# A change to a kernel

A Trainium2 kernel in Tile. Each change is traced through the code before it is run; then its result is given, and at the end why.

## The inputs

From the reference program:

~~~python
D_MODEL = 1024
BATCH = 1
SEQ = 512
DEPTH = 2
SSM_GROUP = 16
N_GROUPS = D_MODEL // SSM_GROUP
SSM_STATE = 64
N_HEADS = 16
HEAD_DIM = D_MODEL // N_HEADS
ATTN_DIM = N_HEADS * HEAD_DIM
D_FF = 4 * D_MODEL
Q_BLOCK = 128
N_A_LAYERS = DEPTH // 2
N_B_LAYERS = DEPTH - N_A_LAYERS
RMS_EPS = 1e-6
DT_MIN = 1e-3
DT_MAX = 1e-1
DEPTH_2 = 1
MEM_LEN = 256
DIFF_HEADS = 8
DIFF_HEAD_DIM = 64
DIFF_V_DIM = 2 * DIFF_HEAD_DIM
DIFF_QK_WIDTH = DIFF_HEADS * 2 * DIFF_HEAD_DIM
DIFF_WIDTH = DIFF_HEADS * DIFF_V_DIM
CONV_WIDTH = D_MODEL
CONV_K = 3
MEM_HEADS = 4
MEM_HEAD_DIM = 256
MEM_WIDTH = MEM_HEADS * MEM_HEAD_DIM
N_BRANCH = 3
D_FF_2 = 4 * D_MODEL
NORM_EPS = 1e-6
MASK_VALUE = -1e30
SPLIT_SIZES = (DIFF_QK_WIDTH, DIFF_QK_WIDTH, DIFF_WIDTH, 3 * CONV_WIDTH, MEM_WIDTH, N_BRANCH * D_MODEL)
SPLIT_POINTS = tuple(int(v) for v in np.cumsum(SPLIT_SIZES)[:-1])
PROJ_WIDTH = int(sum(SPLIT_SIZES))
_drawn_inputs = setup_inputs
def setup_inputs(seed=0):
    out = dict(first_inputs(seed))
    for name, value in second_inputs(seed + 1).items():
        if name != "x":
            out[name + "_2"] = value
    return out
def setup_inputs(seed=0):
    import zlib
    import numpy as np
    out = dict(_drawn_inputs(seed))
    spreads = {}
    factors = {'ssm_a_re': 64.0,
     'norm_mem_g_2': 8.0,
     'q_norm_g_2': 6.577,
     'k_norm_g_2': 6.163,
     'lam_k1_2': 2.997,
     'lam_q2_2': 24.141,
     'lam_k2_2': 64.0,
     'subln_g_2': 11.855,
     'mq_norm_g_2': 8.0,
     'mk_norm_g_2': 8.0,
     'norm_mlp_g_2': 3.802}
    for name, (base, spread) in spreads.items():
        noise = np.random.default_rng([zlib.crc32(name.encode()), seed]).standard_normal(out[name].shape)
        drawn = base * np.exp(spread * noise) if base else spread * noise
        out[name] = __import__('jax').numpy.asarray(drawn.astype(out[name].dtype))
    for name, factor in factors.items():
        out[name] = (out[name] * factor).astype(out[name].dtype)
    return out
~~~

## The kernel

This version passes the check below. Parts that the changes do not touch are left out, as marked.

~~~python
import math
from contextlib import ExitStack
import numpy as np
import concourse.bass as bass
import concourse.tile as tile
from concourse import mybir
F32 = mybir.dt.float32
F32R = mybir.dt.float32r
I32 = mybir.dt.int32
AF = mybir.ActivationFunctionType
ALU = mybir.AluOpType
AX = mybir.AxisListType
P = 128
S = 512
# ... lines 15 to 18 left out
MAGIC = 12582912.0
LAM_INIT = 0.8 - 0.6 * math.exp(-0.3 * 0)
AHEAD = 2
UBUFS = 10
SQ = (0, 1, 2, 3)
WH = (3, 5, 7)
WO = (4, 6, 8)
NT = (1, 2, 3, 5, 7)
# ... lines 27 to 32 stand in the diff
WB = 16
ME = ("PE", "Activation")
TB = 75 - WB
WE = {"1": 1, "2": 0, "3": 1, "4": 1, "a11": 0, "s1": 0, "a12": 0, "s2": 0, "a22": 0, "s4": 0, "s3": 0}
PAIRED = (0, 4, 1, 5, 2, 6, 3, 7)
EM = 0
VX = (0, 0)
DF = (1,)
WL = (1, 1)
FILL = (9, 0, 2, 0, 1, 1, 0, 0, 2, 3, 0, 1, 1, 0, 1, 1, 0, 0, 0, 0, 2, 0, 1, 1, 0, 0, 0, 0, 0, 1, 0, 0, 2, 0, 1, 1, 0, 0, 1, 0, 0, 0, 0, 0, 6, 0, 2, 2, 0, 2, 6, 5, 1, 3)
MULT, ADD, SUB, MAX, MIN = ALU.mult, ALU.add, ALU.subtract, ALU.max, ALU.min
C_MSK, C_SH, C_SF, C_LT, C_HM, C_END = 0, 128, 176, 224, 230, 246
GAINS = ("mlp0", "mlp1", "kv", "mix1", "fin", "mix2", "mlp2", "mem")
G_OFF = {n: 8 * i for i, n in enumerate(GAINS)}
O_QN, O_KN, O_SUB, O_MQ, O_MK, O_BG, O_CW, O_BF, O_END = 64, 65, 66, 67, 69, 71, 95, 119, 120
# ... lines 48 to 72 left out
def layout(**a):
# ... lines 74 to 80 left out
    o["xT"] = c(x.T.reshape(8, P, S).transpose(1, 0, 2))
    o["xU"] = c(x.reshape(64, 8, 64, 16)[:, ::-1].transpose(1, 3, 2, 0).reshape(P, 64, 64))
    o["memT"] = c(f("mem_2")[0].T.reshape(8, P, M).transpose(1, 0, 2))
    def pair(v):
        return v.reshape((32, 2, 64) + v.shape[2:]).transpose(
            (1, 2, 0) + tuple(range(3, 1 + v.ndim))).reshape((P, 32) + v.shape[2:])
    pa = np.empty((P, 3, 32), np.float32)
    pa[:, 0] = pair(np.broadcast_to(f("ssm_log_dt")[0][:, None], (64, 64)))
    pa[:, 1] = pair(f("ssm_a_re")[0])
    pa[:, 2] = pair(f("ssm_a_im")[0])
    o["spA"] = pa
    o["spB"] = np.stack([pair(f("ssm_b_re")[0]), pair(f("ssm_b_im")[0])], axis=1)
    o["spC"] = np.stack([pair(f("ssm_c_re")[0].transpose(0, 2, 1)),
                         pair(f("ssm_c_im")[0].transpose(0, 2, 1))], axis=1)
# ... lines 95 to 101 left out
    pc = np.zeros((P, O_END), np.float32)
    for n, v in zip(GAINS, (f("mlp_norm")[0], f("mlp_norm")[1], f("kv_norm"), f("mix_norm")[1], f("final_norm"),
                            f("norm_mix_g_2")[0], f("norm_mlp_g_2")[0], f("norm_mem_g_2")[0])):
        pc[:, G_OFF[n]:G_OFF[n] + 8] = col(v)
    pc[:, O_QN] = np.tile(f("q_norm_g_2")[0], 2)
    pc[:, O_KN] = np.tile(f("k_norm_g_2")[0], 2)
    pc[:, O_SUB] = f("subln_g_2")[0]
    pc[:, O_MQ:O_MQ + 2] = col(f("mq_norm_g_2")[0])
    pc[:, O_MK:O_MK + 2] = col(f("mk_norm_g_2")[0])
    pc[:, O_BG:O_BG + 24] = col(f("b_gate_2")[0])
    for i in range(3):
        pc[:, O_CW + 8 * i:O_CW + 8 * i + 8] = col(f("conv_w_2")[0][i])
    pc[:, O_BF] = np.tile(f("b_f"), 8)
    o["pcol"] = pc
# ... lines 116 to 120 left out
    def mov(w):
        return c(w.reshape(4, 2, P, 2, S).transpose(3, 0, 2, 1, 4))
    wg = f("ssm_w_glu")[0].reshape(4, 8, 2, 16, 2 * D).transpose(0, 2, 1, 3, 4).reshape(D, 2 * D)
    o["glu"] = stat(wg)
    for l in range(2):
        o[f"w1_{l}"] = stat(f("mlp_w1")[l])
        o[f"w2_{l}"] = stat(f("mlp_w2")[l])
# ... lines 128 to 141 left out
    o["wao"] = stat(f("w_attn_o_2")[0])
    o["wco"] = stat(f("w_conv_o_2")[0])
    o["wmo"] = stat(f("w_mem_o_2")[0])
    o["woo"] = stat(f("w_o_2")[0])
    return o
class Ctx:
# ... lines 148 to 151 left out
        self.wp = self.pool(self.es, "wp", 2)
        self.sm = self.pool(self.es, "sm", 2)
        self.zp = self.pool(self.es, "zp", 16)
# ... lines 155 to 159 left out
    def pool(self, es, n, b, **k):
        return es.enter_context(self.tc.tile_pool(name=n, bufs=b, **k))
# ... lines 162 to 164 left out
    def nm(self, s):
        self.n += 1
        return f"{s}_{self.n}"
    def t(self, s="t", dt=F32):
        return self.tp.tile([P, S], dt, tag="t", name=self.nm(s), bufs=TB - UBUFS)
    def u(self, s="u", dt=F32):
        return self.tp.tile([P, S], dt, tag="u", name=self.nm(s), bufs=UBUFS)
    def x(self, s, dt=F32R):
        return self.zp.tile([P, S], dt, tag="z", name=self.nm(s))
    def ps(self, s="ps"):
        return self.pa.tile([P, S], F32, tag="at", name=self.nm(s))
    def psum(self, bufs, banks=0):
        self.pe_.close()
        self.pa = self.pool(self.pe_, "pa", bufs, space=bass.MemoryType.PSUM, reuse_waits="tile")
        if banks:
            t = [self.pa.tile([P, S], F32, tag=f"bank{i}", name=self.nm("bank"), bufs=1) for i in range(5)]
            self.bank = [(t[2 * i], t[2 * i + 1], t[4][:, 256 * i:256 * i + 256]) for i in range(2)]
    def acc(self, s="acc"):
        return self.pm.tile([P, S], F32, tag="acc", name=self.nm(s))
    def macc(self, s="macc"):
        return self.pq.tile([P, S], F32, tag="mem", name=self.nm(s))
    def load_consts(self):
# ... lines 187 to 193 left out
        self.pc = self.cp.tile([P, O_END], F32, name="pcol")
        self.cr = self.cp.tile([P, 256 + C_LT - C_SH], F32R, name="cstr")
        self.ident_r, self.mask_r, self.sel = self.cr[:, 0:128], self.cr[:, 128:256], self.cr[:, 256:]
    def load_more(self):
        nc = self.nc
        nc.sync.dma_start(self.cst, self.a["cst"])
        nc.scalar.copy(self.ident_r, self.ident)
        nc.scalar.copy(self.mask_r, self.cst[:, C_MSK:C_MSK + 128])
        nc.scalar.copy(self.sel, self.cst[:, C_SH:C_LT])
    def gain(self, n):
        return self.pc[:, G_OFF[n]:G_OFF[n] + 8]
# ... lines 205 to 225 left out
        k, r, acc, xc, sc = mk("ek"), mk("er"), mk("ea"), mk("ex"), mk("es", I32)
# ... lines 227 to 235 left out
        v.scalar_tensor_tensor(out, acc, 1.0, sc.bitcast(F32), ADD, MULT)
    def hilo(self, src, hi, lo):
        self.nc.scalar.copy(hi, src)
        self.nc.vector.tensor_tensor(lo, src, hi.bitcast(F32), SUB)
    def raw(self, ap):
        w = self.wp.tile([P, 8, 128], F32, tag="wraw", name=self.nm("wraw"), bufs=4)
        self.nc.sync.dma_start(w.rearrange("p a b -> p (a b)"), ap.rearrange("p a b -> p (a b)"))
# ... lines 243 to 252 stand in the diff
        o.append(("wf", (0, 0), "kv"))
        v("wv", 1, "kv")
        for m in range(8):
            o.append(("wk", (m, 0), "kv"))
            o.append(("wq", (m, 0), "mix1"))
        o.extend(("wo", (m, 0), None) for m in range(8))
        mlp(1)
        v("wvd", 0, None)
        v("wvd", 1, None)
        win = lambda m: o.append(("win", (m, 0), None))
        proj = [2 * b + i % 2 + 8 * (i // 2) for b in range(4) for i in range(4)] + [56 + m for m in range(8)]
        for n in range(24):
            win(proj[n])
# ... lines 266 to 285 stand in the diff
                for b, y in ((1, 4), (2, 5)):
                    if i >= b and o[i - b][2] == PAIR and (b == 1 or o[i - 1][2] != PAIR):
                        d = y
                self.steps.append((t - d, i, lambda i=i, name=name, idx=idx, x=x: self.parts(i, name, idx, x)))
                t += 4
        self.steps.sort(key=lambda x: x[0])
        self.steps.reverse()
    def parts(self, i, name, idx, gain):
        ap = self.a[name][idx]
        w = self.raw(ap)
        if gain is not None:
            sh = list(ap.shape)
            o = sh[1] * idx[1]
# ... lines 299 to 303 left out
    def narrow(self, w, e):
        hi, lo = (self.hp.tile([P, S], F32R, tag="w", name=self.nm(n), bufs=WB) for n in ("whi", "wlo"))
        x, y = (t.rearrange("p (a b) -> p a b", b=128) for t in (hi, lo))
        self.nc.scalar.copy(x, w)
        e.tensor_tensor(y, w, x.bitcast(F32), SUB)
        return hi, lo
    def combine(self, i, name, idx):
        v, g_ = self.nc.vector, self.nc.gpsimd
        r, q = {}, {}
# ... lines 313 to 321 stand in the diff
                self.nc.scalar.copy(hi, q[key])
                W[n].tensor_tensor(lo, q[key], hi.bitcast(F32), SUB)
            return do
        def sub(n, out, x, y, op=SUB):
            def do():
                if out not in q:
                    q[out] = self.u("ws")
                W[n].tensor_tensor(q[out], q[x], q[y], op)
            return do
        W = {n: (v, g_)[x] for n, x in WE.items()}
        return (load, sub("1", "t", (2, 1), (2, 2), ADD), parts("a11", (1, 1)), parts("s1", "t"), parts("a12", (1, 2)),
                sub("2", "t", "t", (1, 1)), parts("s2", "t"), sub("4", (1, 2), (1, 2), "t"), parts("a22", (2, 2)),
                sub("3", (2, 1), (2, 1), (1, 1)), parts("s4", (1, 2)), parts("s3", (2, 1)))
    def supply(self, t):
        self.now = max(self.now, t)
        while self.steps and self.steps[-1][0] <= self.now:
            self.steps.pop()[2]()
    def weights(self, key):
        assert self.order[self.used] == key, (self.order[self.used], key)
        self.supply(self.at[self.used])
        self.used += 1
        return self.ready.pop(self.used - 1) if key[2] != PAIR else self.ready[self.used - 1]
    def later(self, n, fn):
        self.due.append([n, fn])
    def tick(self):
        now = []
        for d in self.due:
            d[0] -= 1
            if d[0] <= 0:
                now.append(d)
        self.due = [d for d in self.due if d[0] > 0]
        for d in now:
            d[1]()
    def flush(self):
        while self.due:
            self.tick()
    def group(self, name, idx, xs, fold=None, p=None):
        p, run = self.begin(name, idx, xs, fold, p)
        run(0, 8 * len(idx))
        return p
    def begin(self, name, idx, xs, fold=None, p=None):
        pe = self.nc.tensor
        self.tick()
        p = self.acc() if p is None else p
        last = 8 * len(idx) - 1
        w = {}
        def run(k0, k1):
            for i in range(k0, k1):
                if i // 8 not in w:
                    w[i // 8] = self.weights((name, idx[i // 8], fold))
                hi, lo = w[i // 8]
                k = i % 8
                if k and k % 2 == 0:
                    self.supply(self.now + 1)
                xh, xl = xs[0][i], xs[1][i]
                c = slice(128 * (k % 4), 128 * (k % 4) + 128)
                wh, wl = hi[k // 4][:, c], lo[k // 4][:, c]
                pe.matmul(p, wh, xh, start=i == 0, stop=False)
                pe.matmul(p, wh, xl, start=False, stop=False)
                pe.matmul(p, wl, xh, start=False, stop=i == last)
        return p, run
    def tokens(self, name, xs, half, fold=None, each=None):
        pe = self.nc.tensor
        acc = [self.ps("acv") for _ in range(4)]
        for kp in range(4):
            self.tick()
            hi, lo = self.weights((name, (half, kp), fold))
            for kk in range(2):
                k = 2 * kp + kk
                wh, wl = hi[kk], lo[kk]
                for t in range(4):
                    tk = slice(128 * t, 128 * t + 128)
                    xh, xl = xs[0][k][:, tk], xs[1][k][:, tk]
                    pe.matmul(acc[t], xh, wh, start=k == 0, stop=False)
                    pe.matmul(acc[t], xh, wl, start=False, stop=False)
                    pe.matmul(acc[t], xl, wh, start=False, stop=k == 7)
# ... lines 398 to 403 stand in the diff
        acc = [self.u("ssum") for _ in sums]
        sq = [self.u("sq") for _ in range(4)] if sums else None
        for m in range(8):
            a, b = self.x("xh"), self.x("xl")
            if g is None:
                self.hilo(h[m], a, b)
            else:
                s_.activation(a, h[m], AF.Copy, scale=g[:, m:m + 1])
                v.scalar_tensor_tensor(b, h[m], g[:, m:m + 1], a.bitcast(F32), MULT, SUB)
            hi.append(a)
            lo.append(b)
            for i, (f, e) in enumerate(sums):
                q = sq[(len(sums) * m + i) % 4] if m else acc[i]
                s_.activation(q, h[m], AF.Square, scale=1.0 if f is None else f[:, m:m + 1])
                if m:
                    e.tensor_tensor(acc[i], acc[i], q, ADD)
        return (hi, lo), acc
    def halves(self, x, e):
        hi, lo = self.t("sh", F32R), self.t("sl", F32R)
        self.nc.scalar.copy(hi, x)
        e.tensor_tensor(lo, x, hi.bitcast(F32), SUB)
        return hi, lo
    def colsum(self, acc):
        p = self.ps("csum")
        for t in range(4):
            for i, x in enumerate(acc):
# ... lines 430 to 432 left out
    def allsum(self, acc):
        p = self.ps("rbp")
        for i, x in enumerate(acc):
# ... lines 436 to 449 left out
    def bcast(self, dg, name="rb"):
        p = self.allsum(dg)
        rb = self.t(name)
        self.nc.scalar.copy(rb, p)
# ... lines 454 to 459 left out
    def glu(self, x, zs):
        v, s_ = self.nc.vector, self.nc.scalar
        for m in range(8):
            early = self.ps if m < 2 else self.acc
            pg = self.group("glu", [(8 + m, 0)], zs, p=early())
            th = self.t("th")
            s_.activation(th, pg, AF.Tanh, scale=0.5)
            pv = self.group("glu", [(m, 0)], zs, p=early())
            v.scalar_tensor_tensor(th, th, 1.0, pv, ADD, MULT)
            v.scalar_tensor_tensor(x[m], th, 0.5, x[m], MULT, ADD)
        return x
    def mlp(self, h, n, out=None):
        v, s_, g_, pe = self.nc.vector, self.nc.scalar, self.nc.gpsimd, self.nc.tensor
        xs, (sq,) = self.split(h, self.gain(f"mlp{n}"), ((None, EM and g_ or v),))
        R, F, B, wait = {}, {}, {}, []
        L, H = slice(0, 256), slice(256, 512)
        def n0():
            R["q"] = self.halves(sq, g_)
        def n1():
            R["d"] = self.diag(self.rcol(self.colsum(R["q"])))
        def n2():
            R["b"] = self.bcast(R["d"])
            while wait:
                hidden(*wait.pop(0))
        for i, f in zip(NM, (n0, n1, n2)):
            self.later(i, f)
        def cut(src, n, k, o):
            if (n, k) not in B:
                B[n, k] = self.t(n, F32R), self.t(n, F32R)
            a, b = (x[:, 256 * o:256 * o + 256] for x in B[n, k])
            s_.copy(a, src)
            v.tensor_tensor(b, src, a.bitcast(F32), SUB)
            return a, b
        def hidden(src, k, half):
            e = self.t("e")
            v.scalar_tensor_tensor(e, src, 0.0, R["b"], MAX, MULT)
            s_.activation(e, e, AF.Square)
            if not half:
                t = self.u("t1")
                F[k] = e, t
                B[11, k] = cut(e[:, L], "b1t", k, 0)
                v.tensor_tensor(t[:, L], e[:, H], e[:, L], SUB)
                B["t1", k] = cut(t[:, L], "b1t", k, 1)
                return
            e1, t = F.pop(k)
            x, y = self.t("b2", F32R), self.t("b2", F32R)
            self.hilo(e, x, y)
            B[21, k], B[22, k] = (x[:, L], y[:, L]), (x[:, H], y[:, H])
            z = self.u("t2")
            v.tensor_tensor(z[:, L], e[:, H], t[:, L], SUB)
            v.tensor_tensor(z[:, H], e[:, L], z[:, L], SUB)
            x, y = self.t("t24", F32R), self.t("t24", F32R)
            self.hilo(z, x, y)
# ... lines 513 to 538 stand in the diff
                for m in PAIRED:
                    p = self.group(f"w1_{n}", [(8 * c + m, 0)], xs)
                    if "b" in R:
                        hidden(p, m % 4, m // 4)
                    else:
                        u = self.t("u")
# ... lines 545 to 551 stand in the diff
    def scores(self, pairs, s):
        pe = self.nc.tensor
        X, Y, Z = self.bank[s]
        out = [Y[:, 0:128], Z, Y[:, 128:512], X]
        for qb in (1, 3, 0, 2):
            L = 128 * (qb + 1)
            for i, (l, r) in enumerate(pairs):
                pe.matmul(out[qb], l[:, 128 * qb:128 * qb + 128], r[:, 0:L], start=i == 0, stop=False,
                          skip_group_check=True)
            pe.matmul(out[qb][:, L - 128:L], self.ident_r, self.mask_r, start=False, stop=True,
                      skip_group_check=True)
        return out
    def softmax(self, sc, scale=None):
        v, s_ = self.nc.vector, self.nc.scalar
        X, Y, Z = (self.t(n) for n in ("px", "py", "pz"))
        o = [Y[:, 0:128], Z[:, 0:256], Y[:, 128:512], X]
        nm, su, rs = self.small("nm"), self.small("su"), self.small("rs")
        nm2 = nm if scale is None else self.small("nm2")
        for qs in ((1,), (3, 0, 2)) if scale is not None else ((1,), (3,), (0,), (2,)):
            for qb in qs:
                v.tensor_reduce(nm[:, qb:qb + 1], sc[qb], AX.X, MAX, negate=True)
            if scale is not None:
                c = slice(1, 2) if len(qs) == 1 else slice(0, 4)
                v.tensor_tensor(nm2[:, c], nm[:, c], scale[:, c], MULT)
            for qb in qs:
                c = slice(qb, qb + 1)
                s_.activation(o[qb], sc[qb], AF.Exp, bias=nm2[:, c], scale=1.0 if scale is None else scale[:, c],
# ... lines 579 to 581 left out
    def transposed(self, pr, s, z=None):
        pe = self.nc.tensor
        X, Y, Z = self.bank[s]
        Z = Z if z is None else z
        o = [X, Y[:, 0:384], Z, Y[:, 384:512]]
# ... lines 587 to 591 left out
        for p, w in ((X, 512), (Y, 512), (Z, 256)):
            a, b = (self.t(n, F32R)[:, :w] for n in ("ph", "pl"))
            self.hilo(p, a, b)
            hl.append((a, b))
        return [hl[0], tuple(x[:, 0:384] for x in hl[1]), hl[2], tuple(x[:, 384:512] for x in hl[1])]
    def pv(self, o, pt, vh, vl):
        pe = self.nc.tensor
        for kb in range(4):
            ah, al = pt[kb]
            d = o[:, 128 * kb:512]
            pe.matmul(d, vh[kb], ah, start=kb == 0, stop=False, skip_group_check=True)
            pe.matmul(d, vh[kb], al, start=False, stop=False, skip_group_check=True)
            pe.matmul(d, vl[kb], ah, start=False, stop=kb == 3, skip_group_check=True)
    def normed(self, h, rb, g=None):
        v, xs = self.nc.vector, ([], [])
        def each(kp):
            for m in (2 * kp, 2 * kp + 1):
# ... lines 609 to 613 left out
                make = self.x if kp < 3 else lambda s: self.t(s, F32R)
                x, y = make("nh"), make("nl")
                self.hilo(n, x, y)
                xs[0].append(x)
                xs[1].append(y)
        return xs, each
    def token_parts(self, acc, rc):
        v, s_ = self.nc.vector, self.nc.scalar
        vh, vl = [], []
        for t in range(4):
            a, b = self.t("vh", F32R), self.t("vl", F32R)
            s_.activation(a, acc[t], AF.Copy, scale=rc[:, t:t + 1])
# ... lines 626 to 629 left out
    def head_parts(self, acc, rc):
        v, s_ = self.nc.vector, self.nc.scalar
        out = []
        for t in range(4):
            out.append([])
            for i in range(2):
                w = self.t("vhl", F32R)
                hi, lo = (w.rearrange("p (h x d) -> p h x d", x=2, d=64)[:, :, x] for x in range(2))
                src = acc[t][:, 256 * i:256 * i + 256].rearrange("p (h d) -> p h d", d=64)
                s_.activation(hi, src, AF.Copy, scale=rc[:, t:t + 1])
                v.scalar_tensor_tensor(lo, src, rc[:, t:t + 1], hi.bitcast(F32), MULT, SUB)
                out[t].append(w)
        return out
    def pv2(self, o, pt, vs):
        pe = self.nc.tensor
        for kb in range(4):
            ah, al = pt[kb]
            c = slice(128 * kb, 512)
            pe.matmul(o[:, c], vs[kb], ah, start=kb == 0, stop=False, skip_group_check=True)
            pe.matmul(o[0:64, c], vs[kb][:, 0:64], al, start=False, stop=kb == 3, skip_group_check=True)
    def fox(self, h):
        nc, v, s_, g_, pe = self.nc, self.nc.vector, self.nc.scalar, self.nc.gpsimd, self.nc.tensor
        a = self.a
        xs, (sq,) = self.split(h, None, ((None, v),))
# ... lines 654 to 668 left out
        acc = self.tokens("wv", xs, 0, "kv")
# ... lines 670 to 678 left out
        s_.activation(f1, f1, AF.Exp, scale=-1.0)
        s_.activation(f1, f1, AF.Ln, bias=self.ones[:, 0:1])
# ... lines 681 to 685 left out
        L, R = self.t("L"), self.t("R")
# ... lines 687 to 729 left out
        oh, ol, part = [], [], []
# ... lines 731 to 746 left out
        fill = lambda: next(more, None)
# ... lines 748 to 757 left out
        with self.tc.manual_schedule(engines={mybir.EngineType.PE}):
            sf = head(0)
            for n in range(16):
# ... lines 761 to 772 left out
                pv, lo = self.ps("pv"), self.t("olo")
# ... lines 774 to 796 left out
    def square_parts(self, z, fast=False):
        g_ = self.nc.gpsimd
        q, hi, lo = self.t("sq"), self.t("qh", F32R), self.t("ql", F32R)
# ... lines 800 to 806 left out
    def rms(self, qs, half, width, put, back=True, when=WH):
# ... lines 808 to 810 left out
        R = {}
# ... lines 812 to 848 left out
    def ssm(self, es):
        nc, tc, a = self.nc, self.tc, self.a
        v, g_, s_, pe = nc.vector, nc.gpsimd, nc.scalar, nc.tensor
# ... lines 852 to 854 left out
        s2 = self.pool(es, "s2", 2)
# ... lines 856 to 870 left out
        def fill():
            for _ in range(next(fills)):
                next(mem, None)
# ... lines 874 to 893 left out
        ldt, are, aim = pa[:, 0], pa[:, 1], pa[:, 2]
        T = sp.tile([P, 8, 256], F32, name="tt")
        hr, hi = (sp.tile([P, 8, 128], F32, name=f"hb{j}") for j in range(2))
# ... lines 897 to 930 left out
        for _ in range(2):
# ... lines 932 to 968 left out
        nr, den, t1, t2 = small("nr", 32), small("den", 32), small("t1", 32), small("t2", 32)
        be = sp.tile([P, 2, 32], F32, name="be")
# ... lines 971 to 983 left out
        for w in (1, 2, 4):
            br, bi = lr[:, w:w + 1].to_broadcast([P, w, 32]), li[:, w:w + 1].to_broadcast([P, w, 32])
# ... lines 986 to 1009 left out
        tl, th = (er[:, 0], tlm, ep[:, 0]), (er[:, 1], ei[:, 1], ep[:, 1])
        zh, zl = [], []
        st = [{} for _ in range(4)]
        def tw(n, b=1):
            return s2.tile([P, 8, 64], F32, name=self.nm(n), tag=n, bufs=b)
# ... lines 1015 to 1031 left out
        def scale(Q):
# ... lines 1033 to 1143 left out
        def gelu(Q):
            y = st[Q]["y"]
            zt = [s2.tile([P, S], F32, name=self.nm("zt"), tag="zt") for _ in range(2)]
            for hf in range(2):
# ... lines 1148 to 1150 left out
                for g2 in range(2):
                    src = p.rearrange("p (j g c) -> p j g c", g=2, c=64)[:, :, g2]
# ... lines 1153 to 1161 left out
        with tc.manual_schedule(engines={mybir.EngineType.DVE, mybir.EngineType.Pool}):
            inputs(0)
            outputs(0)
            c3, s3 = (t.rearrange("p (l g) -> p l g", g=32)[:, 1:3].unsqueeze(3) for t in (cs, sn))
# ... lines 1166 to 1216 left out
    def mem_kv(self):
        nc, v, s_, g_, pe, a = self.nc, self.nc.vector, self.nc.scalar, self.nc.gpsimd, self.nc.tensor, self.a
        self.mkd = self.dp.tile([4, P, S], F32, name="mkd")
        self.mvd = self.dp.tile([4, P, S], F32, name="mvd")
        mt, first = [], None
        for i in range(4):
# ... lines 1223 to 1225 left out
            first = first or self.raw(a["wmk"][0, 0])
# ... lines 1227 to 1251 left out
        for h in range(4):
            z = tmp("mz")
            for j in range(2):
                w = first or self.raw(a["wmk"][2 * h + j, 0])
                first = None
# ... lines 1257 to 1279 left out
        hi, lo = [], []
# ... lines 1281 to 1295 left out
                wl = self.wp.tile([P, 8, 128], F32R, tag="wraw", name=self.nm("wmvl"), bufs=4).rearrange("p a b -> p (a b)")
# ... lines 1297 to 1312 left out
    def second(self, h):
        nc, v, s_, g_, pe, a = self.nc, self.nc.vector, self.nc.scalar, self.nc.gpsimd, self.nc.tensor, self.a
        pc, cst = self.pc, self.cst
# ... lines 1316 to 1319 left out
        xs, (sq1, sq2) = self.split(h, gg, ((None, v), (gf, g_)))
# ... lines 1321 to 1329 left out
        sc_ = self.cp.tile([P, 4 + 24], F32, name="scaled")
# ... lines 1331 to 1367 left out
        acc = self.tokens("wvd", xs, 0)
        vh, vl = self.token_parts(acc, rc)
        xn, each = self.normed(h, lambda: N["b"], gg)
        acc = self.tokens("wvd", xs, 1, None, each)
# ... lines 1372 to 1374 left out
        xs = xn
# ... lines 1376 to 1380 left out
        def steps(run):
# ... lines 1382 to 1419 left out
        ths = {}
        def gate(br, m):
            p, run = self.begin("win", [(56 + 8 * br + m, 0)], xs)
            yield from steps(run)
            th = self.t("th")
            s_.activation(th, p, AF.Tanh, scale=0.5, bias=sc_[:, 4 + 8 * br + m:5 + 8 * br + m])
            ths[br, m] = th
            yield
        zm, zq, mq = [], [], []
        def mqueries(m):
            p, run = self.begin("win", [(48 + m, 0)], xs)
            yield from steps(run)
            z, q = self.t("zm"), self.t("zmq")
            s_.copy(z, p)
# ... lines 1434 to 1437 left out
            if m % 2:
                g_.tensor_tensor(q, q, zq[m - 1], ADD)
                x, y = self.t("qh", F32R), self.t("ql", F32R)
                s_.copy(x, q)
                g_.tensor_tensor(y, q, x.bitcast(F32), SUB)
                mq.append((x, y))
        def fillers():
            for n in range(9, 16):
                yield from project(n)
            for m in range(8):
                yield from gate(0, m)
# ... lines 1449 to 1451 left out
        def fill(n):
            for _ in range(n):
                next(more, None)
# ... lines 1455 to 1459 left out
        oraw, osq, oh, ol = [], [], [], []
        self.rest = WL[1] and g_ or v
        with self.tc.manual_schedule(engines={mybir.EngineType.PE}):
            for n in range(9):
                list(project(n))
# ... lines 1465 to 1468 left out
            fill(4)
            two = softmaxed(0, 1, scored(0, 1))
            for hd in range(8):
                fill(4)
                if hd < 7:
                    sc = scored(hd + 1, 0)
                (o0, r0), (o1, r1_) = one, two
# ... lines 1476 to 1479 left out
                fill(DF[0])
                pt = self.transposed(o0, 1, self.ps("pz")[:, 0:256])
                if hd < 7:
                    one = softmaxed(hd + 1, 0, sc)
                fill(3 - DF[0])
                if hd < 6:
                    prepare(hd + 2)
                fill(1)
                cs = slice(128 * (hd % 4), 128 * (hd % 4) + 128)
                o = self.ps("pv")
                self.pv(o, pt, [t[:, cs] for t in vh], [t[:, cs] for t in vl])
                r = self.t("oraw")
                s_.copy(r, o)
                oraw.append(r)
                if hd < 7:
                    sc = scored(hd + 1, 1)
                    two = softmaxed(hd + 1, 1, sc)
# ... lines 1497 to 1500 left out
                if hd == 3:
                    vh, vl = ([self.t(n, F32R) for _ in range(4)] for n in ("vh", "vl"))
                    for i, t in enumerate(vh + vl):
# ... lines 1504 to 1510 left out
        g_.memset(mkr, 0.0)
        y, q = (self.sm.tile([P, 2, 4], F32, name=self.nm(n), tag=n) for n in ("mny", "mnq"))
        self.newton(mkr[:, :, 0:4], mks, y, q)
        while len(zm) < 8:
            fill(1)
            if len(zm) in (3, 6) and len(oh) < 4 * (len(zm) // 3):
                for hd in range(len(oh), len(oh) + 4):
                    p = self.rbc(N["o", hd // 4], hd % 4, True)
                    v.scalar_tensor_tensor(oraw[hd], oraw[hd], sc_[:, 1:2], p, MULT, MULT)
                    x, y = self.t("oh", F32R), self.t("ol", F32R)
                    self.hilo(oraw[hd], x, y)
                    oh.append(x)
                    ol.append(y)
# ... lines 1524 to 1542 stand in the diff
            nc.sync.dma_start(t, self.mvd[i])
            x, y = self.t("vmh", F32R), self.t("vml", F32R)
            self.hilo(t, x, y)
            vmh.append(x)
            vml.append(y)
        mqk = {}
        def mprepare(hd):
            kr = self.t("mkr")
            nc.sync.dma_start(kr, self.mkd[hd])
            p = self.rbc(N["mk"], hd, True, M)
            for j in range(2):
                z = kr[:, M * j:M * j + M]
                v.scalar_tensor_tensor(z, z, pc[:, O_MK + j:O_MK + j + 1], p, MULT, MULT)
            kh, kl = self.t("mkh", F32R), self.t("mkl", F32R)
            self.hilo(kr, kh, kl)
            q = []
            for j in range(2):
                x, y = self.t("mqh", F32R), self.t("mql", F32R)
                g = sc_[:, 2 + j:3 + j]
                s_.activation(x, zm[2 * hd + j], AF.Copy, scale=g)
# ... lines 1563 to 1597 stand in the diff
            pts = []
            for i in range(2):
                p = self.ps("msc")
                for u in range(2):
                    qb = 2 * i + u
                    o = p[:, M * u:M * u + M]
                    n = 0
                    for j in range(2):
                        tq = slice(128 * qb, 128 * qb + 128)
                        jk = slice(M * j, M * j + M)
                        for l, r in ((q[j][0], kh), (q[j][0], kl), (q[j][1], kh)):
                            pe.matmul(o, l[:, tq], r[:, jk], start=n == 0, stop=n == 5, skip_group_check=True)
                            n += 1
                v.tensor_reduce(nm[:, 2 * i:2 * i + 2], p.rearrange("p (u m) -> p u m", m=M), AX.X, MAX, negate=True)
                rq = N["mq"][:, :, hd]
                v.tensor_tensor(nm[:, 2 * i:2 * i + 2], nm[:, 2 * i:2 * i + 2], rq[:, 2 * i:2 * i + 2], MULT)
                e = self.t("mp")
                for u in range(2):
                    qb = 2 * i + u
                    s_.activation(e[:, M * u:M * u + M], p[:, M * u:M * u + M], AF.Exp, bias=nm[:, qb:qb + 1],
                                  scale=rq[:, qb:qb + 1], accum_out=su[:, qb:qb + 1])
                pts.append(e)
            v.reciprocal(rs, su)
# ... lines 1621 to 1627 stand in the diff
                for qb in range(4):
                    o = M * (qb % 2) + 128 * mb
                    pe.transpose(p[:, 128 * qb:128 * qb + 128], pts[qb // 2][:, o:o + 128], self.ident)
                x, y = self.t("mph", F32R), self.t("mpl", F32R)
                self.hilo(p, x, y)
# ... lines 1633 to 1639 stand in the diff
                n = 0
                for mb in range(2):
                    i = 2 * mb + hd // 2
# ... lines 1643 to 1664 stand in the diff
def program(nc, tc, a):
    K = Ctx(nc, tc, a)
    K.load_consts()
    K.plan()
    K.dp = K.es.enter_context(tc.tile_pool(name="dp", bufs=1, space=bass.MemoryType.DRAM))
    with ExitStack() as es:
        K.x2d = K.dp.tile([8, P, S], F32, name="x2d")
        with tc.manual_schedule(engines={mybir.EngineType.PE}):
            zs = K.ssm(es)
    with ExitStack() as es:
        K.hp = K.pool(es, "hp", WB, reuse_waits="tile")
        K.ones_r = K.pool(es, "op", 1, reuse_waits="tile").tile([P, 128], F32R, name="ones_r")
        nc.scalar.copy(K.ones_r, K.ones)
# ... lines 1678 to 1691 left out
def kernel(**inputs):
# ... lines 1693 to 1699 left out
    a["y"] = nc.dram_tensor("y", (P, 8, S), F32, kind="ExternalOutput").ap()
# ... lines 1701 to 1704 left out
    return np.ascontiguousarray(y.transpose(2, 1, 0).reshape(1, S, D))
~~~

## The check

Each version is built for the chip and then run in the instruction-level simulator with its race detector on. The run must end, and the outputs must be finite and agree with the reference within bounds. A version can fail by a data race, a semaphore race, a deadlock, NaN or inf, wrong values, a read of memory that it has not written, or a refusal by the build. The simulator fills memory that was never written with NaN and refuses most reads of bytes that still belong to an earlier tile. Tile gives a tile its slot at its first write; tiles of one tag take their slots in the order in which the code first writes them, while other ready work may be reordered; a deadlock over slots is found when the kernel is built.

## Change 1, to the kernel above

~~~diff
--- before.py
+++ after.py
@@ -27,6 +27,7 @@
 NF = (1, 2, 5)
 NM = (1, 2, 3)
 PAIR = "pair"
+SW = ("wmo", "wco", "woo")
 N0 = (-16, -11, -10, -9, -8, -7, -6, -6, -4, -4, -3, -1)
 N1 = (-10, -7, -6, -5, -4, -4, -3, -3, -2, -2, -1, 0)
 LEAD = (N0, N1)
@@ -243,10 +244,11 @@
         return w
     def plan(self):
         o = [("glu", (m + d, 0), None) for m in range(8) for d in (8, 0)]
+        two = lambda n, m0, c=0: o.extend((n, ((m, c), (m + 1, c)), PAIR) for m in range(m0, m0 + 8, 2))
         def mlp(n):
             for c in range(4):
                 o.extend((f"w1_{n}", (8 * c + m, 0), None) for m in PAIRED)
-                o.extend((f"w2_{n}", (m, c), PAIR) for m in range(0, 8, 2))
+                two(f"w2_{n}", 0, c)
         mlp(0)
         v = lambda n, half, g: o.extend((n, (half, kp), g) for kp in range(4))
         v("wv", 0, "kv")
@@ -266,20 +268,23 @@
         for m in range(48, 56):
             win(m)
         o.extend(("wao", (m, 0), None) for m in range(8))
-        for n in range(24):
-            win((24, 40, 32)[n % 3] + n // 3)
-        for br, w in ((2, "wmo"), (1, "wco")):
-            for m in range(8):
-                win(56 + 8 * br + m)
-                o.append((w, (m, 0), None))
-        o.extend(("woo", (m, 0), None) for m in range(8))
+        for n in range(12):
+            m = (24, 40, 32)[n % 3] + n // 3 * 2
+            o.append(("win", ((m, 0), (m + 1, 0)), PAIR))
+        for br in (2, 1):
+            two("win", 56 + 8 * br)
+        for w in ("wmo", "wco", "woo"):
+            if w in SW:
+                two(w, 0)
+            else:
+                o.extend((w, (m, 0), None) for m in range(8))
         mlp(2)
         self.order, self.used, self.now, self.ready, self.steps, self.at = o, 0, 0, {}, [], []
         t = 0
         for i, (name, idx, x) in enumerate(o):
             self.at.append(t)
             if x == PAIR:
-                self.steps.extend((t + d, i, f) for d, f in zip(LEAD[0 if idx[0] == 0 else 1], self.combine(i, name, idx)))
+                self.steps.extend((t + d, i, f) for d, f in zip(LEAD[o[i - 1][2] == PAIR], self.combine(i, name, idx)))
                 t += 7
             else:
                 d = 4 * AHEAD
@@ -313,9 +318,14 @@
         self.ready[i] = r
         def load():
             for o in range(2):
-                for k in range(2):
-                    t = q[o + 1, k + 1] = self.t("pw")
-                    self.nc.sync.dma_start(t, self.a[name][idx[0] + o, idx[1]][:, 4 * k:4 * k + 4].rearrange("p a b -> p (a b)"))
+                ap = self.a[name][idx[o]]
+                if name[:2] == "w2":
+                    for k in range(2):
+                        q[o + 1, k + 1] = self.t("pw")
+                        self.nc.sync.dma_start(q[o + 1, k + 1], ap[:, 4 * k:4 * k + 4].rearrange("p a b -> p (a b)"))
+                else:
+                    w = self.raw(ap).rearrange("p a b -> p (a b)")
+                    q[o + 1, 1], q[o + 1, 2] = w[:, 0:S], w[:, S:2 * S]
         def parts(n, key):
             def do():
                 hi, lo = r[n] = [self.hp.tile([P, S], F32R, tag="w", name=self.nm(n), bufs=WB) for n in ("whi", "wlo")]
@@ -398,6 +408,55 @@
             if each is not None:
                 each(kp)
         return acc
+    def pair(self, name, idx, B, h1, h2, add):
+        self.tick()
+        w = self.weights((name, idx, PAIR))
+        L, H = slice(0, 256), slice(256, 512)
+        X, Y, Z, V = self.ps("sx")[:, L], self.ps("sy")[:, L], self.ps("sz")[:, L], self.acc("sv")[:, L]
+        o = {11: h1[:, L], 12: h1[:, H], 21: h2[:, L], 22: h2[:, H]}
+        seen = set()
+        for p, a, b, start, into in ((X, "a11", 11, True, (11,)), (Y, "s1", "t1", True, (22,)),
+                                     (Z, "a12", 21, True, (11,)), (X, "s2", "t2", False, (12,)),
+                                     (V, "a22", "t4", True, (21,)), (Y, "s4", 22, False, (12,)),
+                                     (X, "s3", "t3", False, (21, 22))):
+            hi, lo = w[a]
+            for k in range(4):
+                xh, xl = B[b, k]
+                c = slice(128 * k, 128 * k + 128)
+                for i, (l, r) in enumerate(((hi, xh), (hi, xl), (lo, xh))):
+                    self.nc.tensor.matmul(p, l[:, c], r, start=start and k == i == 0, stop=k == 3 and i == 2,
+                                          skip_group_check=True)
+            for q in into:
+                add(o[q], p, q not in seen)
+                seen.add(q)
+            if a != "s3":
+                self.supply(self.now + 1)
+    def fresh(self, o, p, first):
+        if first:
+            self.nc.scalar.copy(o, p)
+        else:
+            self.nc.vector.tensor_tensor(o, p, o, ADD)
+    def pair_new(self, name, idx, B, n="pn"):
+        o = self.t(n), self.t(n)
+        self.pair(name, idx, B, *o, self.fresh)
+        return o
+    def quarters(self, B, k, e1, e2, make, e=None):
+        v = e or self.nc.vector
+        L, H = slice(0, 256), slice(256, 512)
+        t, z = self.u("tq"), self.u("tq")
+        v.tensor_tensor(t[:, L], e1[:, H], e1[:, L], SUB)
+        v.tensor_tensor(t[:, H], e1[:, H], e2[:, H], SUB)
+        v.tensor_tensor(z[:, L], e2[:, H], t[:, L], SUB)
+        v.tensor_tensor(z[:, H], e2[:, L], z[:, L], SUB)
+        for src, l, r in ((t, "t1", "t3"), (e2, 21, 22), (z, "t2", "t4")):
+            x, y = make("qx"), make("qy")
+            self.hilo(src, x, y)
+            B[l, k], B[r, k] = (x[:, L], y[:, L]), (x[:, H], y[:, H])
+        if k % 2 == 0:
+            B["x", k] = make("qx"), make("qy")
+        x, y = (w[:, 256 * (k % 2):256 * (k % 2) + 256] for w in B["x", k - k % 2])
+        self.hilo(e1[:, L], x, y)
+        B[11, k] = x, y
     def split(self, h, g=None, sums=()):
         v, s_ = self.nc.vector, self.nc.scalar
         hi, lo = [], []
@@ -513,26 +572,7 @@
             B["t2", k], B["t4", k] = (x[:, L], y[:, L]), (x[:, H], y[:, H])
             v.tensor_tensor(t[:, H], e1[:, H], e[:, H], SUB)
             B["t3", k] = cut(t[:, H], "t3t", k // 2, k % 2)
-        def pair(key, h1, h2):
-            self.tick()
-            w = self.weights(key)
-            X, Y, Z, V = self.ps("sx")[:, L], self.ps("sy")[:, L], self.ps("sz")[:, L], self.acc("sv")[:, L]
-            o = {11: h1[:, L], 12: h1[:, H], 21: h2[:, L], 22: h2[:, H]}
-            for p, a, b, start, into in ((X, "a11", 11, True, (11,)), (Y, "s1", "t1", True, (22,)),
-                                         (Z, "a12", 21, True, (11,)), (X, "s2", "t2", False, (12,)),
-                                         (V, "a22", "t4", True, (21,)), (Y, "s4", 22, False, (12,)),
-                                         (X, "s3", "t3", False, (21, 22))):
-                hi, lo = w[a]
-                for k in range(4):
-                    xh, xl = B[b, k]
-                    c = slice(128 * k, 128 * k + 128)
-                    for i, (l, r) in enumerate(((hi, xh), (hi, xl), (lo, xh))):
-                        pe.matmul(p, l[:, c], r, start=start and k == i == 0, stop=k == 3 and i == 2,
-                                  skip_group_check=True)
-                for q in into:
-                    v.tensor_tensor(o[q], p, o[q], ADD)
-                if a != "s3":
-                    self.supply(self.now + 1)
+        add = lambda o, p, first: v.tensor_tensor(o, p, o, ADD)
         with self.tc.manual_schedule(engines={getattr(mybir.EngineType, e) for e in ME}):
             for c in range(4):
                 B.clear()
@@ -545,7 +585,7 @@
                         s_.copy(u, p)
                         wait.append((u, m % 4, m // 4))
                 for m in range(0, 8, 2):
-                    pair((f"w2_{n}", (m, c), PAIR), h[m], h[m + 1])
+                    self.pair(f"w2_{n}", ((m, c), (m + 1, c)), B, h[m], h[m + 1], add)
                     if c == 3 and out is not None:
                         self.nc.sync.dma_start(out[:, m], h[m])
                         self.nc.sync.dma_start(out[:, m + 1], h[m + 1])
@@ -1524,19 +1564,36 @@
         fill(1)
         self.rms(mq, False, 256, lambda c, r: N.update(mq=c), False)
         self.later(3, lambda: N.update(mk=self.rows_back(mkr, 2)))
-        mrg = []
-        def merge(w, ins, br):
-            for m in range(8):
-                if (br, m) not in ths:
-                    list(gate(br, m))
-                th = ths.pop((br, m))
-                p = self.group(w, [(m, 0)], ins)
-                v.scalar_tensor_tensor(th, th, 1.0, p, ADD, MULT)
-                if br == 0:
-                    mrg.append(th)
-                else:
-                    v.tensor_tensor(mrg[m], mrg[m], th, ADD)
-        merge("wao", (oh, ol), 0)
+        X = {}
+        L, H = slice(0, 256), slice(256, 512)
+        for k in range(4):
+            e = [self.u("xe") for _ in range(2)]
+            for i in range(2):
+                g_.tensor_tensor(e[i], xs[0][k + 4 * i].bitcast(F32), xs[1][k + 4 * i].bitcast(F32), ADD)
+            X[11, k] = xs[0][k][:, L], xs[1][k][:, L]
+            X[21, k], X[22, k] = ((xs[0][k + 4][:, c], xs[1][k + 4][:, c]) for c in (L, H))
+            t, z = self.u("tq"), self.u("tq")
+            v.tensor_tensor(t[:, L], e[0][:, H], e[0][:, L], SUB)
+            v.tensor_tensor(t[:, H], e[0][:, H], e[1][:, H], SUB)
+            v.tensor_tensor(z[:, L], e[1][:, H], t[:, L], SUB)
+            v.tensor_tensor(z[:, H], e[1][:, L], z[:, L], SUB)
+            x, y = xs[0][k][:, H], xs[1][k][:, H]
+            self.hilo(t[:, L], x, y)
+            X["t1", k] = x, y
+            if k % 2 == 0:
+                X["x", k] = self.x("t3h"), self.x("t3l")
+            x, y = (w[:, 256 * (k % 2):256 * (k % 2) + 256] for w in X["x", k - k % 2])
+            self.hilo(t[:, H], x, y)
+            X["t3", k] = x, y
+            x, y = self.t("t24", F32R), self.t("t24", F32R)
+            self.hilo(z, x, y)
+            X["t2", k], X["t4", k] = (x[:, L], y[:, L]), (x[:, H], y[:, H])
+        mrd = self.dp.tile([8, P, S], F32, name="mrd")
+        for m in range(8):
+            th = ths.pop((0, m))
+            p = self.group("wao", [(m, 0)], (oh, ol))
+            v.scalar_tensor_tensor(th, th, 1.0, p, ADD, MULT)
+            nc.sync.dma_start(mrd[m], th)
         vmh, vml = [], []
         for i in range(4):
             t = self.t("vmr")
@@ -1563,35 +1620,33 @@
                 v.scalar_tensor_tensor(y, zm[2 * hd + j], g, x.bitcast(F32), MULT, SUB)
                 q.append((x, y))
             mqk[hd] = (kh, kl, q)
-        ch, cl, cv = [], [], {}
+        ys, cv = [], {}
         def conv(n):
-            m, i = n // 3, n % 3
-            cw = lambda k: pc[:, O_CW + 8 * k + m:O_CW + 8 * k + m + 1]
-            p = self.group("win", [((24, 40, 32)[i] + m, 0)], xs)
-            if i == 0:
-                cv[m] = self.t("cx")
-                s_.copy(cv[m], p)
-            elif i == 1:
-                c, y = cv[m], self.t("cx")
-                v.tensor_tensor(c, c, p, MULT)
-                v.tensor_scalar(y, c, cw(2), None, MULT)
-                v.scalar_tensor_tensor(y[:, 1:], c[:, :S - 1], cw(1), y[:, 1:], MULT, ADD)
-                v.scalar_tensor_tensor(y[:, 2:], c[:, :S - 2], cw(0), y[:, 2:], MULT, ADD)
-                cv[m] = y
-            else:
-                y = cv[m]
-                v.tensor_tensor(y, y, p, MULT)
-                x, l = self.t("ch", F32R), self.t("cl", F32R)
-                self.hilo(y, x, l)
-                ch.append(x)
-                cl.append(l)
-        jobs = [lambda n=n: conv(n) for n in range(24)]
+            m, i = n // 3 * 2, n % 3
+            cw = lambda k, m: pc[:, O_CW + 8 * k + m:O_CW + 8 * k + m + 1]
+            c0 = (24, 40, 32)[i] + m
+            p = self.pair_new("win", ((c0, 0), (c0 + 1, 0)), X, "cx")
+            for j in range(2):
+                if i == 0:
+                    cv[m + j] = p[j]
+                elif i == 1:
+                    c, y = cv[m + j], p[j]
+                    v.tensor_tensor(c, c, y, MULT)
+                    v.tensor_scalar(y, c, cw(2, m + j), None, MULT)
+                    v.scalar_tensor_tensor(y[:, 1:], c[:, :S - 1], cw(1, m + j), y[:, 1:], MULT, ADD)
+                    v.scalar_tensor_tensor(y[:, 2:], c[:, :S - 2], cw(0, m + j), y[:, 2:], MULT, ADD)
+                    cv[m + j] = y
+                else:
+                    y = cv[m + j]
+                    v.tensor_tensor(y, y, p[j], MULT)
+                    ys.append(y)
+        jobs = [lambda n=n: conv(n) for n in range(12)]
         def fill(n):
             for _ in range(n):
                 jobs.pop(0)()
         mprepare(0)
-        fill(2)
-        omh, oml = [], []
+        fill(1)
+        om = []
         for hd in range(4):
             kh, kl, q = mqk.pop(hd)
             nm, su, rs = self.small("nm"), self.small("su"), self.small("rs")
@@ -1621,7 +1676,7 @@
             for qb in range(4):
                 o = pts[qb // 2][:, M * (qb % 2):M * (qb % 2) + M]
                 v.tensor_scalar(o, o, rs[:, qb:qb + 1], None, MULT)
-            fill(2)
+            fill(1)
             pt = []
             for mb in range(2):
                 p = self.ps("mpt")
@@ -1633,7 +1688,7 @@
                 pt.append((x, y))
             if hd < 3:
                 mprepare(hd + 1)
-            fill(2)
+            fill(1)
             for dt in range(2):
                 p = self.ps("mo")
                 cs = slice(M * (hd % 2) + 128 * dt, M * (hd % 2) + 128 * dt + 128)
@@ -1643,22 +1698,63 @@
                     for l, r in ((vmh[i], pt[mb][0]), (vmh[i], pt[mb][1]), (vml[i], pt[mb][0])):
                         pe.matmul(p, l[:, cs], r, start=n == 0, stop=n == 5)
                         n += 1
-                x, y = self.t("omh", F32R), self.t("oml", F32R)
-                self.hilo(p, x, y)
-                omh.append(x)
-                oml.append(y)
+                x = self.t("om")
+                s_.copy(x, p)
+                om.append(x)
         fill(len(jobs))
-        merge("wmo", (omh, oml), 2)
-        merge("wco", (ch, cl), 1)
+        for br in (2, 1):
+            for m in range(0, 8, 2):
+                c0 = 56 + 8 * br + m
+                p = self.pair_new("win", ((c0, 0), (c0 + 1, 0)), X, "th")
+                for j in range(2):
+                    s_.activation(p[j], p[j], AF.Tanh, scale=0.5, bias=sc_[:, 4 + 8 * br + m + j:5 + 8 * br + m + j])
+                    ths[br, m + j] = p[j]
+        def merges(w, src, make, br):
+            if w in SW:
+                B = {}
+                for k in range(4):
+                    self.quarters(B, k, src[k], src[k + 4], make)
+                for m in range(0, 8, 2):
+                    p = self.pair_new(w, ((m, 0), (m + 1, 0)), B)
+                    for j in range(2):
+                        merged(m + j, br, p[j])
+            else:
+                ins = [], []
+                for x in src:
+                    a_, b_ = make("mh"), make("ml")
+                    self.hilo(x, a_, b_)
+                    ins[0].append(a_)
+                    ins[1].append(b_)
+                for m in range(8):
+                    merged(m, br, self.group(w, [(m, 0)], ins))
+        def merged(m, br, p):
+            th = ths.pop((br, m))
+            v.scalar_tensor_tensor(th, th, 1.0, p, ADD, MULT)
+            if br == 2:
+                x = self.t("mrg")
+                nc.sync.dma_start(x, mrd[m])
+                mrg.append(x)
+            v.tensor_tensor(mrg[m], mrg[m], th, ADD)
+        mrg = []
+        merges("wmo", om, self.x, 2)
+        merges("wco", ys, lambda n: self.t(n, F32R), 1)
         out = []
         for m in range(8):
             x = self.t("x2r")
             nc.sync.dma_start(x, self.x2d[m])
             out.append(x)
-        ms_, _ = self.split(mrg)
-        for m in range(8):
-            p = self.group("woo", [(m, 0)], ms_)
-            v.scalar_tensor_tensor(out[m], p, 0.5, out[m], MULT, ADD)
+        if "woo" in SW:
+            B = {}
+            for k in range(4):
+                self.quarters(B, k, mrg[k], mrg[k + 4], self.x if k < 2 else lambda n: self.t(n, F32R))
+            add = lambda o, p, first: v.scalar_tensor_tensor(o, p, 0.5, o, MULT, ADD)
+            for m in range(0, 8, 2):
+                self.pair("woo", ((m, 0), (m + 1, 0)), B, out[m], out[m + 1], add)
+        else:
+            ms_, _ = self.split(mrg)
+            for m in range(8):
+                p = self.group("woo", [(m, 0)], ms_)
+                v.scalar_tensor_tensor(out[m], p, 0.5, out[m], MULT, ADD)
         return out
 INS = ("cst", "idb", "bcs", "xT", "xU", "memT", "spA", "spB", "spC", "gd", "gB", "pcol", "lamv", "glu", "w1_0", "w2_0", "w1_1",
        "w2_1", "w1_2", "w2_2", "wk", "wv", "wf", "wq", "wo", "win", "wvd", "wmk", "wmv", "wao", "wco", "wmo", "woo")
~~~

### Trace

1. The diff by hunk.
   - `SW` is a new module tuple.
   - `plan`: `two` emits PAIR entries whose idx is a pair of indices. The conv `win`, the gates 2 and 1, and `wmo`, `wco`, `woo` become pairs. The LEAD choice now depends on the previous entry.
   - `combine.load`: reads `idx[o]`. Non-`w2` weights go through `raw` (tag `wraw`, 4 slots).
   - New methods: `pair`, `fresh`, `pair_new` (two `t` tiles), and `quarters` (two `u` tiles plus tiles from `make`).
   - `mlp`: calls `self.pair` with an `add` lambda.
   - `second`: builds `X` partly in place in `xs` and spills the branch-0 merge to DRAM `mrd`.
   - `conv` and the `fill` counts change. `om` is kept as plain F32.
   - `merges` and the `woo` block use `quarters` with makers `self.x` (tag `z`) or `self.t`.

2. Weight order. Does each `weights` call meet its entry in `order`? After eight `wao`, the plan has 12 `win` pairs: n=0 gives (24,25), n=1 (40,41), n=2 (32,33), n=3 (26,27), and n=11 (38,39). `conv` computes `c0 = (24, 40, 32)[i] + m` with `m = n // 3 * 2`, so n=11 gives 32+6=38. The gates run 72..79 and then 64..71 in both places. Then `wmo`, `wco`, `woo` have pairs m=0,2,4,6 in both. The keys `((m, 0), (m + 1, 0))` agree, so the assertion holds.

3. The removed `list(gate(br, m))` guard for branch 0. Does `ths.pop((0, m))` find its entry? `fillers` yields `gate(0, m)` for all m. The plan puts 56..63 before the query columns 48..55, and `while len(zm) < 8` runs until all queries exist, so the eight gates come first.

4. Conv jobs: 12 exist. The printed calls take 1 before the loop and 2 per head, so 1+8=9. `fill(len(jobs))` takes the last 3, and no pop comes from an empty list.

5. `raw` in `combine`. Two `wraw` tiles per pair live from the load to the step `s3`. With N1 the load is at t-10 and the end at t. Successive pairs are 7 apart, so the next load is at t-3 and the third at t+4. At most two pairs, four tiles, are held, which matches `bufs=4`. `q[o + 1, 1]` and `q[o + 1, 2]` are disjoint halves of one F32 tile, and `sub` writes them in place after the earlier reads in code order.

6. `pair` with `fresh`. Is each quarter written before it is added to? `a11` into 11 is first, then `s1` into 22, `a12` into 11 (second), `s2` into 12, `a22` into 21, `s4` into 12 (second), and `s3` into 21 and 22 (second). Each first visit is a ScalarE copy from PSUM, so no unwritten byte is read. The adds have one PSUM input and one SBUF input, within the limit of one PSUM tensor input that the Trainium skill's page on PSUM gives for VectorE.

7. `X` in place. For each k the sums `e[i]` are formed on GpSimd from SBUF operands before `hilo` writes `xs[0][k][:, H]`. `X[11, k]` keeps the L half, and index k+4 is not overwritten. The dependences follow code order.

8. Tag `z` for `X`. `zp` is opened as `self.pool(self.es, "zp", 16)`, and `x` passes no `bufs`, so there are 16 slots. `normed` uses `self.x` for kp=0,1,2: two m, hi and lo, so 3×4=12. `X["x", k]` adds two tiles at k=0 and two at k=2, giving 16. That fills the tag exactly, once the earlier split's tiles are released.

9. Tag `z` for `wmo`. `merges("wmo", om, self.x, 2)` takes the `w in SW` branch, since `SW` contains `"wmo"`. It calls `self.quarters(B, k, src[k], src[k + 4], make)` for k=0..3 with `make = self.x`. Do these tiles fit in 16 slots? Each call runs `x, y = make("qx"), make("qy")` for three sources, so 6 tiles. At even k `B["x", k]` adds 2.
   - k=0: 8, running total 8.
   - k=1: 6, total 14.
   - k=2: 8, total 22.
   - k=3: 6, total 28.
   Every slot may be free at the start, because the last `X` read is in the gate pairs just before. Even so, 16 slots end inside k=2: tiles 15 and 16 are `t`'s hi and lo, and tile 17 is the hi of `e2`.

10. Can an earlier `z` tile be released so that tile 17 gets a slot? The last readers are all in the four `pair_new` calls after the k loop. Tile 1 (t1, t3 of k=0) is read by `s1` and by `s3`. In pair 0, `s3` accumulates into X after `a11`, and `a11` at k=2 reads `B[11, 2]`, which lies in tiles 21 and 22. The e2 tile of k=0 is read by `s4`, which comes in Y after `s1` at k=3, needing tiles 23 and 24. The z tile is read by `s2`, again in X after `a11`. Each needs tiles numbered past 17.

11. The exception is `B["x", 0]`, tiles 7 and 8, read last by `a11` at k=0 and 1. Even if PE work were reordered so that all four pairs' reads ran early, two slots would return. That serves tiles 17 and 18 only, while 28 are wanted and 26 would still need to be live. Tiles of one tag take slots in code order, so tile 19 waits for tiles held by products that wait for tile 21 onward. This is a cycle on every schedule.

12. The other uses, for comparison. `woo` uses `self.x if k < 2`, so 14 in `z`, and the other 14 in `t`. `wco` puts all 28 in `t`, which has `TB - UBUFS` = 75-16-10 = 49 slots. A full `t` total needs lines left out. Neither affects the cycle in `wmo`.

13. Weighing. The bookkeeping of keys, jobs, first writes and `wraw` closes, and no operand looked at is refused. Step 9 is certain: 28 simultaneously live tiles under tag `z` with 16 slots, with no release before the first full pair. The forecast is that slot allocation stalls at the third `z` tile of k=2 for `wmo` (at most two tiles later), and that the build reports the deadlock.

Verdict before the run: it deadlocks (chance of passing: 3 in 100).

### Result

The version deadlocked.

~~~text
DeadlockException: Deadlock detected!
Tile qx_3984_19626 (needed by I-19628, InstTensorCopy from kernel.py::239) is waiting for a slot of tag 'z' of pool 'zp' (bufs=16); all of that tag's slots are held by qx_3964_19580, qx_3966_19584, qx_3968_19588, qx_3970_19592, qx_3974_19602, qx_3976_19606, qx_3978_19610, qx_3982_19622, qy_3965_19581, qy_3967_19585, qy_3969_19589, qy_3971_19593, qy_3975_19603, qy_3977_19607, qy_3979_19611, qy_3983_19623.
Tile whi_4009_19700 (needed by I-19702, InstTensorCopy from kernel.py::332) is waiting for a slot of tag 'w' of pool 'hp' (bufs=16); all of that tag's slots are held by whi_3948_19462, whi_3950_19479, whi_3952_19496, whi_3954_19514, whi_3958_19536, whi_3960_19554, whi_4000_19660, whi_4007_19683, wlo_3949_19463, wlo_3951_19480, wlo_3953_19497, wlo_3955_19515, wlo_3959_19537, wlo_3961_19555, wlo_4001_19661, wlo_4008_19684.
Tile wraw_4040_19883 (needed by I-19884, InstDMACopy from kernel.py::243) is waiting for a slot of tag 'wraw' of pool 'wp' (bufs=4); all of that tag's slots are held by wraw_3956_19519, wraw_3957_19521, wraw_4015_19740, wraw_4016_19742.
If the tiles on a line above must be live at the same time, raise bufs= for their tag or give some of them another tag.
  line 1797, in kernel: with tile.TileContext(nc, schedule_with_timeline_sim=True) as tc:
~~~

## Trying a fix

Steps 9 to 11 found it: `qx_3984_19626` is the seventeenth `z` tile wanted against `bufs=16`, and the `w` and `wraw` lines queue behind it. Twelve tiles need another home; moving `k >= 2` to tag `t`, as `woo` does, leaves 14 in `z`.

~~~diff
--- before.py
+++ after.py
@@ -1714,5 +1714,5 @@
                 B = {}
                 for k in range(4):
-                    self.quarters(B, k, src[k], src[k + 4], make)
+                    self.quarters(B, k, src[k], src[k + 4], make if k < 2 else lambda n: self.t(n, F32R))
                 for m in range(0, 8, 2):
                     p = self.pair_new(w, ((m, 0), (m + 1, 0)), B)
~~~

For `wmo`, 14 tiles go to `z` and 14 to `t`. Tag `t` then holds `ys` 8, `ths` 16, the remaining `om` and the new tiles: at most 40 before the product tiles, against 49. `wco`, hidden until now, peaks near 46: `mrg` 8, `ths` 8, two `ys`, 28 quarters. Tiles kept by left-out lines could exceed that margin, and values after `wmo` are untested; both seem less likely than a pass. Chance of passing: 83 in 100.

The patched version passed the check.

The run confirms that 14 `wmo` tiles in `z` and 14 in `t` let the build finish, and that the steps it had hidden, `wco` and `woo` among them, pass. The patched version was not run on a chip. The patch cures the fault and keeps `wmo` in pairs; it gives up 14 slots of `t` for that time. The counts for `t`, 40 and 46, leave out tiles in unprinted lines, so the run does not prove them.

## Why change 1 failed

Tiles of one tag need as many slots as must be live at once, and an early tile gives its slot back only when all its readers can run without a later tile that is still waiting for a slot. The rule follows from the note on slots under "The check", and the code's order of making and reading settles the case.

Before the change these lines were protected because `wmo` took `omh` and `oml`, 16 tiles from tag `t`, and put nothing in `z`.

On a chip. The build stops while the instructions are being ordered, so no program exists and nothing reaches a chip.

The trace in hindsight. The forecast was right, and step 9 decided it. Steps 10 and 11 gave the reason that too few slots return; the message shows the shared `B["x", 0]` pair still held, so even the allowed exception had not occurred. Step 12 left the total of tag `t` open; the patched version's run shows that `wco` builds with all its parts there.

To carry over. When a change makes a loop keep more tiles under a tag, count the tiles of that tag that must be written before the last reader of an earlier one can finish, add those of the tag that are still held, and compare the sum with the tag's slots.
